# A change to a kernel

A Trainium2 kernel in Tile. Each change is traced through the code before it is run; then its result is given, and at the end why.

## The inputs

From the reference program:

~~~python
D_MODEL = 1024
BATCH = 1
SEQ = 256
DEPTH = 2
GRID_W = 64
CTX_LEN = 256
N_EVEN = (DEPTH + 1) // 2
N_ODD = DEPTH // 2
EPS = 1e-6
A_CH = D_MODEL // 2
CONV_K = 31
B_CH = D_MODEL // 2
B_HEADS = 8
B_HD = B_CH // B_HEADS
CHUNK = 128
IN_E = 2 * A_CH + 2 * B_CH
QK_NOPE = 128
QK_ROPE = 64
V_HD = 128
MLA_HEADS = D_MODEL // V_HD
Q_RANK = 384
KV_RANK = 256
IN_O = Q_RANK + KV_RANK + QK_ROPE
ROPE_AXIS = QK_ROPE // 2
ROPE_FREQS = ROPE_AXIS // 2
ROPE_BASE = 10000.0
Q_BLOCK = 128
ATTN_SCALE = (QK_NOPE + QK_ROPE) ** -0.5
D_FF = 2816
N_EXPERTS = 8
TOP_K = 2
D_EXPERT = 3584
DEPTH_2 = 1
HEAD_DIM = 64
ATTN_SCALE_2 = HEAD_DIM ** -0.5
SWA_HEADS = 8
SWA_KV_HEADS = 2
SWA_WINDOW = 128
SWA_Q = SWA_HEADS * HEAD_DIM
SWA_KV = SWA_KV_HEADS * HEAD_DIM
SSM_WIDTH = 512
SSM_GROUP = 16
SSM_GROUPS = SSM_WIDTH // SSM_GROUP
SSM_STATE = 64
DT_MIN = 0.001
DT_MAX = 0.1
MOBA_HEADS = 8
MOBA_KV_HEADS = 2
MOBA_BLOCK = 256
MOBA_TOPK = 3
MOBA_Q_CHUNK = 64
MOBA_Q = MOBA_HEADS * HEAD_DIM
def setup_inputs(seed=0):
    out = dict(first_inputs(seed))
    for name, value in second_inputs(seed + 1).items():
        if name != "x":
            out[name + "_2"] = value
    return out
def setup_inputs(seed=0):
    import zlib
    import numpy as np
    out = dict(_drawn_inputs(seed))
    spreads = {}
    factors = {'e_conv_b': 8.0,
     'e_ln_a_g': 7.093,
     'e_ln_a_b': 7.167,
     'e_ln_v_g': 8.0,
     'e_ln_v_b': 8.0,
     'e_b_s': 8.0,
     'o_g_q': 8.0,
     'o_g_kv': 8.0,
     'norm_mix_2': 5.911,
     'sinks_2': 77.425,
     'lam_re_2': 64.0,
     'lam_im_2': 37.52,
     'log_step_2': 39.384,
     'b_re_2': 52.28,
     'b_im_2': 53.024,
     'c_re_2': 52.872,
     'c_im_2': 51.68,
     'norm_ffn_2': 8.721,
     'norm_final_2': 22.541}
    for name, (base, spread) in spreads.items():
        noise = np.random.default_rng([zlib.crc32(name.encode()), seed]).standard_normal(out[name].shape)
        drawn = base * np.exp(spread * noise) if base else spread * noise
        out[name] = __import__('jax').numpy.asarray(drawn.astype(out[name].dtype))
    for name, factor in factors.items():
        out[name] = (out[name] * factor).astype(out[name].dtype)
    return out
~~~

## The kernel

This version passes the check below. Parts that the changes do not touch are left out, as marked.

~~~python
import math
from contextlib import ExitStack
from itertools import chain
import numpy as np
import concourse.bass as bass
import concourse.tile as tile
from concourse import mybir
from concourse.bass import ds
F32 = mybir.dt.float32
F32R = mybir.dt.float32r
I32 = mybir.dt.int32
AF = mybir.ActivationFunctionType
ALU = mybir.AluOpType
AX = mybir.AxisListType
ET = mybir.EngineType
# ... lines 16 to 21 left out
        self.at = {}
        self.parts = []
# ... lines 24 to 26 left out
        self.at[name] = (self.n, arr.shape[1])
# ... lines 28 to 38 left out
def pack(inp):
# ... lines 40 to 63 left out
    xs = np.stack([f["x"][0, :128], f["x"][0, 128:], f["ctx"][0, :128], f["ctx"][0, 128:]], axis=1)
# ... lines 65 to 79 left out
    out["eff13"] = np.stack([np.concatenate([blk(w1, slice(c * 128, c * 128 + 128)),
                                             blk(w3, slice(c * 128, c * 128 + 128))], axis=1) for c in range(22)])
    u = []
    for c0, c1 in FF_GROUPS:
        for d in range(2):
            for c in range(c0, c1, 2):
                u.append(blk(w2[c * 128:(c + 2) * 128], slice(d * 512, d * 512 + 512)))
# ... lines 87 to 91 left out
    for cs in (kv, np.arange(384)):
        for h in range(2):
            u.append(blk(w[h * 512:(h + 1) * 512], cs))
# ... lines 95 to 97 left out
    out["ouqn"] = np.stack([np.concatenate(nope[4 * i:4 * i + 4], axis=1) for i in range(2)])
    rp = []
    for c in range(4):
        for pm in (np.arange(64), perm):
            rp.append(blk(w, np.concatenate([2 * c * 192 + 128 + pm, (2 * c + 1) * 192 + 128 + pm])))
    out["ouqr"] = np.stack([np.concatenate(rp[4 * i:4 * i + 4], axis=1) for i in range(2)])
    w = f["o_w_ukv"][0]
    kc = [blk(w, slice(h * 256, h * 256 + 128)) for h in range(8)]
    vc = [blk(w, np.concatenate([np.arange(h * 256 + 128, h * 256 + 256) for h in range(4 * b, 4 * b + 4)]))
          for b in range(2)]
    out["oukv"] = np.stack([np.concatenate(vc, axis=1), np.concatenate(kc, axis=1)])
# ... lines 109 to 113 left out
    moe = np.empty((8, 42, 128, 2048), np.float32)
    for e in range(8):
        for b in range(7):
            cs = slice(b * 512, (b + 1) * 512)
            for z, w in enumerate((w1[e], w3[e])):
                for h in range(2):
                    moe[e, b * 4 + z * 2 + h] = blk(w[h * 512:(h + 1) * 512], cs)
        for u in range(14):
            moe[e, 28 + u] = blk(w2[e][u * 256:(u + 1) * 256])
    out["moe"] = moe
    r8 = np.arange(8, dtype=np.float32)
    tri = (r8[None, :] < r8[:, None]).astype(np.float32)
    out["cmoe"] = np.concatenate([
        np.broadcast_to(tri.reshape(1, 64), (128, 64)), np.broadcast_to(r8, (128, 8)),
# ... lines 128 to 134 stand in the diff
        z = np.zeros((2, 64, 16, 2, 16), np.float32)
        for g in range(2):
            z[g, :, :, g, :] = v[:, g].transpose(1, 0, 2)
        return z.reshape(128, 512)
    out["ssmp"] = np.stack([pad_states(f["b_re_2"][0]), pad_states(f["b_im_2"][0]),
                            pad_states(f["c_re_2"][0].transpose(0, 2, 1)),
                            pad_states(f["c_im_2"][0].transpose(0, 2, 1))], axis=1)
    w = f["w_in_2"][0]
    hd = lambda o, c: np.concatenate([np.arange(o + c * 64, o + c * 64 + 64),
                                      np.arange(o + (c + 4) * 64, o + (c + 4) * 64 + 64)])
    ch = [np.arange(768 + c * 128, 896 + c * 128) for c in range(4)]
    ch += [np.arange(512, 640)] + [hd(0, c) for c in range(4)]
    ch += [np.arange(1792, 1920)] + [hd(1280, c) for c in range(4)]
    out["w2in"] = np.stack([np.concatenate([blk(w, ch[2 * i]), blk(w, ch[2 * i + 1])], axis=1) for i in range(7)]
# ... lines 149 to 155 left out
    for d in range(4):
        u.append(np.concatenate([gch(0, 2 * d), gch(0, 2 * d + 1)], axis=1))
        u.append(np.concatenate([gch(2, 2 * d), gch(2, 2 * d + 1)], axis=1))
        u.append(np.concatenate(two(ws, d) + two(wm, d), axis=1))
    wg = f["w_glu_2"][0]
    for z in range(2):
        u.append(np.concatenate([blk(wg, slice(c * 128 + o, c * 128 + o + 128))
                                 for c in (2 * z, 2 * z + 1) for o in (0, 512)], axis=1))
    for d in range(4):
        u.append(np.concatenate([gch(1, 2 * d), gch(1, 2 * d + 1)], axis=1))
    for d in range(2):
        u.append(np.concatenate(two(wb, 2 * d) + two(wb, 2 * d + 1), axis=1))
    w = f["w_out_2"][0]
    for d in range(2):
        for h in range(2):
            u.append(blk(w[h * 512:(h + 1) * 512], slice(d * 512, d * 512 + 512)))
    out["w2mix"] = np.stack(u)
    w1, w2 = f["w_ff1_2"][0], f["w_ff2_2"][0]
    out["w2ff"] = np.stack([z for i in range(16) for z in (
        np.concatenate([blk(w1, slice(c * 128, c * 128 + 128)) for c in (2 * i, 2 * i + 1)], axis=1),
        blk(w2[i * 256:(i + 1) * 256]))])
    q = np.arange(128, dtype=np.float32)
    own = np.where(q[:, None] >= q[None, :], q[:, None] - q[None, :], np.float32(1e30))
    prev = q[:, None] - q[None, :] + 128
    win = np.where(prev < 128, prev, np.float32(1e30))
    out["dist"] = np.stack([np.concatenate([own, win, own], axis=1), np.concatenate([own, prev, own], axis=1)], axis=1)
    t = np.arange(256)
    pos = np.stack([t // 64, t % 64], axis=1).astype(np.float32)
    inv = (np.float32(10000.0) ** (-np.arange(16, dtype=np.float32) / np.float32(16))).astype(np.float32)
    ang = (pos[:, :, None, None] * inv) * np.ones((1, 1, 2, 1), np.float32)
    cs = np.cos(ang.astype(np.float32)).reshape(256, 64)
    sn = (np.sin(ang.astype(np.float32)) * np.array([-1.0, 1.0], np.float32)[None, None, :, None]).reshape(256, 64)
    out["ropen"] = np.stack([z.reshape(2, 128, 64).transpose(1, 0, 2) for z in (cs, sn)], axis=1)
    out["ropet"] = np.stack([np.concatenate([z.T, z.T], axis=0) for z in (cs, sn)], axis=1)
    return {k: np.ascontiguousarray(v, dtype=np.float32) for k, v in out.items()}
# ... lines 191 to 196 stand in the diff
class K:
    def __init__(self, nc, tc, a, es):
        self.nc, self.tc, self.a, self.es = nc, tc, a, es
        self.spare = None
        self.rings, self.turn = [], 0
    def pool(self, name, bufs=1, **kw):
        return self.es.enter_context(self.tc.tile_pool(name=name, bufs=bufs, **kw))
    def unit(self, src, n=2048):
        if self.spare is not None:
            raw = self.spare()
        else:
            pool, name = self.rings[self.turn % len(self.rings)]
            self.turn += 1
            raw = pool.tile([128, 2048], F32, name=name)
        self.nc.sync.dma_start(raw[:, :n], src)
        return raw
    def split(self, src, n):
        h = self.whl.tile([128, 1024], F32R, name="wh")
        l = self.whl.tile([128, 1024], F32R, name="wl")
        self.nc.scalar.copy(h[:, :n], src)
        self.nc.vector.tensor_sub(l[:, :n], src, h[:, :n].bitcast(F32))
        return h[:, :n], l[:, :n]
    def halves(self, src, n=1024):
        raw = self.unit(src, 2 * n)
        return [self.split(raw[:, h * n:(h + 1) * n], n) for h in range(2)]
    def mm3(self, ps, s, m, first, last):
        mm = self.nc.tensor.matmul
        mm(ps, s[0], m[0], start=first, stop=False)
        mm(ps, s[0], m[1], start=False, stop=False)
        mm(ps, s[1], m[0], start=False, stop=last)
    def rsqrt(self, v, n):
# ... lines 228 to 236 left out
        for _ in range(3):
# ... lines 238 to 255 left out
        for _ in range(3):
# ... lines 257 to 265 left out
    def four(self):
        return ([self.pO.tile([128, 512], F32, name="psO") for _ in range(2)]
                + [self.pA.tile([128, 512], F32, name="psA") for _ in range(2)])
# ... lines 269 to 273 left out
def run(gen, n=None):
    while n is None or n > 0:
        if next(gen, None) is None:
            return
        n = n and n - 1
def ada_part(k, l, i):
    nc, a = k.nc, k.a
    ps = k.pT.tile([128, 512], F32, name="psT")
    for kc in range(8):
        raw = k.unit(a["w_ada"][l, kc * 128:(kc + 1) * 128, i * 2048:(i + 1) * 2048])
# ... lines 284 to 288 left out
    for j in range(4):
        src = a["b_ada"][l, i * 2048 + j * 512:i * 2048 + (j + 1) * 512].unsqueeze(0)
# ... lines 291 to 293 left out
    pt = k.pT.tile([128, 512], F32, name="psT")
# ... lines 295 to 332 left out
        k.nc.vector.tensor_scalar(d, k.ident, rs, None, op0=ALU.mult)
        return d
def mod_T(k, sums, A, B, H, L, by_tile=True):
# ... lines 336 to 340 left out
    for g, d2 in order:
        sl = slice(g * 256, (g + 1) * 256)
        if g not in dg:
            dg[g] = [sums.diag(2 * g + t) for t in range(2)]
        ps = k.pA.tile([128, 512], F32, name="psA")
# ... lines 346 to 351 left out
        for z in range(2):
            d = 2 * d2 + z
            zs = slice(z * 256, (z + 1) * 256)
# ... lines 355 to 362 left out
def layer0_mixer(k):
# ... lines 364 to 374 left out
    w0 = k.halves(a["ein"][0])
# ... lines 376 to 390 left out
            ps = k.pA.tile([128, 512], F32, name="psA") if c else k.pO.tile([128, 512], F32, name="psO")
# ... lines 392 to 401 left out
    for b in (1, 0):
        pss = [k.pA.tile([128, 512], F32, name="psA") for _ in range(2)] + [
            (k.pA if b else k.pO).tile([128, 512], F32, name="psA" if b else "psO") for _ in range(2)]
        for h in range(2):
            raw = k.unit(a["ein"][4 + 2 * b + h])
            for q in range(2):
                w = k.split(raw[:, q * 1024:(q + 1) * 1024], 1024)
                for kk in range(2):
                    kc = h * 4 + q * 2 + kk
                    sl = slice(kk * 512, (kk + 1) * 512)
                    for t in range(4):
                        ts_ = slice(t * 128, (t + 1) * 128)
# ... lines 414 to 436 left out
    pcv = k.pA.tile([128, 512], F32, name="psA")
# ... lines 438 to 446 left out
        sl = slice(t, t + 256)
# ... lines 448 to 466 left out
    at = []
    for t in range(4):
        ps = (k.pO if t % 2 else k.pT).tile([128, 512], F32, name="psO" if t % 2 else "psT")
# ... lines 470 to 480 left out
        ps = k.pT.tile([128, 512], F32, name="psT")
# ... lines 482 to 484 left out
        nc.scalar.activation(s, ps, AF.Silu, scale=lg[:, c:c + 1], bias=lb[:, c:c + 1])
# ... lines 486 to 489 left out
        ps = k.pA.tile([128, 512], F32, name="psA")
# ... lines 491 to 495 left out
        ps = k.pA.tile([128, 512], F32, name="psA")
# ... lines 497 to 500 left out
    def out_part(d, h, pss, tmajor=False):
        raw = k.unit(a["ewout"][2 * d + h])
# ... lines 503 to 508 left out
        for q, kk, t in idx:
            kc = (1 - h) * 4 + q * 2 + kk
            sl = slice(kk * 512, (kk + 1) * 512)
            ts_ = slice(t * 128, (t + 1) * 128)
            k.mm3(pss[t], (catH[:, kc, ts_], catL[:, kc, ts_]), (ws[q][0][:, sl], ws[q][1][:, sl]),
                  h == 0 and q == 0 and kk == 0, h == 1 and q == 1 and kk == 1)
    pss0 = ([k.pO.tile([128, 512], F32, name="psO") for _ in range(2)]
            + [k.pA.tile([128, 512], F32, name="psA") for _ in range(2)])
# ... lines 517 to 520 left out
    pss1 = ([k.pA.tile([128, 512], F32, name="psA") for _ in range(2)]
            + [k.pO.tile([128, 512], F32, name="psO") for _ in range(2)])
# ... lines 523 to 532 left out
def residual(k, t, d, ps, g, sums=True):
    nc = k.nc
    m = k.tmp.tile([128, 512], F32, name="act", bufs=k.nact)
    sl = slice(d * 512, (d + 1) * 512)
# ... lines 537 to 540 left out
def layer0_ffn(k):
# ... lines 542 to 546 left out
    w0 = k.halves(a["eff13"][0])
# ... lines 548 to 555 left out
    for c0, c1 in FF_GROUPS:
        hid = {}
# ... lines 558 to 561 left out
                ps = k.pA.tile([128, 512], F32, name="psA")
# ... lines 563 to 570 left out
            hH = p.tile([128, 512], F32R, name="hidH")
            hL = p.tile([128, 512], F32R, name="hidL")
# ... lines 573 to 578 left out
        last = c1 == FF_GROUPS[-1][1]
        for d in range(2):
# ... lines 581 to 587 left out
            for c, cc, t in idx:
                if c not in ws:
                    raw = k.unit(a["eff2"][un + (c - c0) // 2], 1024)
# ... lines 591 to 595 left out
                ts_ = slice(t * 128, (t + 1) * 128)
# ... lines 597 to 604 left out
    k.nc.scalar.activation(H, ps, AF.Identity, scale=g)
    k.nc.vector.scalar_tensor_tensor(L, ps, g, H.bitcast(F32), op0=ALU.mult, op1=ALU.subtract)
def layer1_attention(k):
# ... lines 608 to 617 left out
    w0 = k.halves(a["owin"][0], 768)
# ... lines 619 to 622 left out
    def w_in(b, ntile, widths):
        pss = [k.pA.tile([128, 512], F32, name="psA") for _ in range(2)]
        if ntile == 4:
            pss += [k.pO.tile([128, 512], F32, name="psO") for _ in range(2)]
        for h in range(2):
            ws = k.halves(a["owin"][2 * b + h], 768) if b + h else w0
            run(ada, 1)
            for q, w in enumerate(ws):
                for kk in range(2):
                    kc = h * 4 + q * 2 + kk
                    for t in range(ntile):
                        sl = slice(kk * 384, kk * 384 + widths[t])
                        ts_ = slice(t * 128, (t + 1) * 128)
# ... lines 636 to 638 left out
    def latent(pss, width, g, name):
# ... lines 640 to 650 left out
        H = p.tile([128, nch, n * 128], F32R, name=name + "H", tag=tag, bufs=2)
        L = p.tile([128, nch, n * 128], F32R, name=name + "L", tag=tag, bufs=2)
        for c in range(nch):
            ps = k.pA.tile([128, 512], F32, name="psA")
# ... lines 655 to 672 left out
    raw = k.unit(a["oukv"][0])
    v = k.big.tile([128, 4, 1024], F32, name="xTH")
    for b in range(2):
        w = k.split(raw[:, b * 1024:(b + 1) * 1024], 1024)
        for t in range(4):
            ps = k.pA.tile([128, 512], F32, name="psA")
            for kc in range(2):
                sl = slice(kc * 512, (kc + 1) * 512)
                ts_ = slice(t * 128, (t + 1) * 128)
                k.mm3(ps, (kvT[0][:, kc, ts_], kvT[1][:, kc, ts_]), (w[0][:, sl], w[1][:, sl]), kc == 0, kc == 1)
            nc.scalar.copy(v[:, t, b * 512:(b + 1) * 512], ps)
    ps = k.pA.tile([128, 512], F32, name="psA")
# ... lines 685 to 688 left out
    raw = k.unit(a["oukv"][1])
# ... lines 690 to 693 left out
            ps = k.pA.tile([128, 512], F32, name="psA")
# ... lines 695 to 700 left out
    for u in range(2):
        raw = k.unit(a["ouqn"][u], 1536)
# ... lines 703 to 705 left out
                ps = k.pA.tile([128, 512], F32, name="psA")
# ... lines 707 to 711 left out
    for u in range(2):
        raw = k.unit(a["ouqr"][u], 1536)
        for b in range(2):
            w = k.split(raw[:, b * 768:(b + 1) * 768], 768)
            ps = k.pA.tile([128, 512], F32, name="psA")
# ... lines 717 to 725 left out
    for c in range(4):
        pts = [p.tile([128, 4, 256], F32, name="PT", bufs=2) for _ in range(2)]
        for qt in range(2):
            qs = slice(qt * 128, (qt + 1) * 128)
            S = [k.pA.tile([128, 512], F32, name="psA") for _ in range(2)]
            for z in range(2):
                nc.tensor.matmul(S[z], qT[:, 2 * c + z, qs], kT[:, 2 * c + z, :], start=True, stop=False)
            for z in range(2):
                zs = slice(z * 64, (z + 1) * 64)
                nc.tensor.matmul(S[z], qr[zs, c, qs], kpT[zs, :], start=False, stop=True)
            for z in range(2):
                P = softmax(k, S[z], ATT_SCALE)
                pt = k.pT.tile([128, 512], F32, name="psT")
# ... lines 739 to 741 left out
        for z in range(2):
            h = 2 * c + z
            po = k.pO.tile([128, 512], F32, name="psO")
# ... lines 745 to 760 left out
    pb = k.pO.tile([128, 512], F32, name="psO")
# ... lines 762 to 765 left out
    pl = [k.pO.tile([128, 512], F32, name="psO") for _ in range(2)]
    for d in range(2):
        pss = [k.pA.tile([128, 512], F32, name="psA") for _ in range(2)]
        for h in range(2):
            raw = k.unit(a["owo"][2 * d + h])
# ... lines 771 to 774 left out
            for q, kk, t in idx:
                kc = h * 4 + q * 2 + kk
                sl = slice(kk * 512, (kk + 1) * 512)
                ts_ = slice(t * 128, (t + 1) * 128)
# ... lines 779 to 798 left out
ALL_ENGINES = [ET.SP, ET.PE, ET.DVE, ET.Activation, ET.Pool]
def moe(k):
    nc, a = k.nc, k.a
    p = k.es.enter_context(k.tc.tile_pool(name="moe", bufs=1))
    cm = k.cm
    tri = cm[:, 0:64].rearrange("p (a b) -> p a b", a=8)
    r8 = cm[:, 64:72]
# ... lines 806 to 811 left out
    def order(v, lead, name):
# ... lines 813 to 816 left out
        b0, b1 = v.unsqueeze(n).to_broadcast(sh), v.unsqueeze(n + 1).to_broadcast(sh)
        nc.vector.tensor_tensor(big, b0, b1, op=ALU.is_gt)
        nc.vector.tensor_tensor(eq, b0, b1, op=ALU.is_equal)
        tr = tri if n == 1 else tri.unsqueeze(1).to_broadcast(sh)
# ... lines 821 to 823 left out
        nc.vector.tensor_reduce(rk, big, axis=AX.X, op=ALU.add)
# ... lines 825 to 829 left out
    ps = k.pA.tile([128, 512], F32, name="psA")
    for i, m in enumerate((U, ones)):
# ... lines 832 to 840 left out
    S0 = p.tile([128, 2, 256], F32R, name="S", bufs=2)
# ... lines 842 to 848 left out
    perm = p.tile([128, 8, 8], F32, name="perm")
    nc.vector.tensor_tensor(perm, er.unsqueeze(1).to_broadcast([128, 8, 8]), r8.unsqueeze(2).to_broadcast([128, 8, 8]),
                            op=ALU.is_equal)
    info = p.tile([128, 24], F32, name="info")
    w2 = p.tile([128, 8, 8], F32, name="permw")
    for i, v in enumerate((r8, pc[:, 2, :])):
        nc.vector.tensor_tensor(w2, perm, v.unsqueeze(1).to_broadcast([128, 8, 8]), op=ALU.mult)
        nc.vector.tensor_reduce(info[:, i * 8:(i + 1) * 8], w2, axis=AX.X, op=ALU.add)
    nc.vector.tensor_tensor(led, info[:, 8:16], caps, op=ALU.subtract)
    nc.vector.tensor_scalar(led, led, 0.0, None, op0=ALU.max)
    nc.vector.tensor_reduce(info[:, 16:17], led, axis=AX.X, op=ALU.max)
    infoi = p.tile([128, 24], I32, name="infoi")
    nc.vector.tensor_copy(infoi[:, 0:17], info[:, 0:17])
    def permuted(v, name):
        out = p.tile(sh3, F32, name=name)
        w = p.tile([128, 2, 8, 8], F32, name="permw2")
        nc.vector.tensor_tensor(w, v.unsqueeze(2).to_broadcast([128, 2, 8, 8]),
                                perm.unsqueeze(1).to_broadcast([128, 2, 8, 8]), op=ALU.mult)
        nc.vector.tensor_reduce(out, w, axis=AX.X, op=ALU.add)
        return out
    posr = permuted(pc[:, 0:2, :], "posr")
    selr = permuted(sel, "selr")
    sel1 = p.tile(sh3, F32, name="sel1")
    sel2 = p.tile(sh3, F32, name="sel2")
    nc.vector.tensor_scalar(sel1, rk, 0.0, None, op0=ALU.is_equal)
    nc.vector.tensor_scalar(sel2, rk, 1.0, None, op0=ALU.is_equal)
    m1 = p.tile([128, 2], F32, name="m1")
    nc.vector.tensor_reduce(m1, lg, axis=AX.X, op=ALU.max)
    lw = p.tile(sh3, F32, name="lw")
    nc.vector.tensor_tensor(lw, lg, sel2, op=ALU.mult)
    m2 = p.tile([128, 2], F32, name="m2")
    nc.vector.tensor_reduce(m2, lw, axis=AX.X, op=ALU.add)
# ... lines 881 to 888 left out
    nc.vector.tensor_tensor(gt, sel1, g1.unsqueeze(2).to_broadcast(sh3), op=ALU.mult)
    nc.vector.tensor_tensor(lw, sel2, e2.unsqueeze(2).to_broadcast(sh3), op=ALU.mult)
    nc.vector.tensor_add(gt, gt, lw)
    gater = permuted(gt, "gater")
    def slots(r, base, out, n=128):
        for t in range(2):
            nc.vector.tensor_scalar(out[:, t, :], iota[:, base:base + n], posr[:, t, r:r + 1], selr[:, t, r:r + 1],
                                    op0=ALU.is_equal, op1=ALU.mult)
    def slots_T(S, name):
        pt = k.pA.tile([128, 512], F32, name="psA")
        for t in range(2):
            nc.tensor.transpose(pt[:, t * 128:(t + 1) * 128], S[:, t, :].bitcast(F32), k.ident)
# ... lines 901 to 918 stand in the diff
        H = p.tile([128, 8, 128], F32R, name=name + "H", bufs=bufs)
        L = p.tile([128, 8, 128], F32R, name=name + "L", bufs=bufs)
        for d in range(0, 8, 4):
            src = xf[:, d:d + 4, z * 128:(z + 1) * 128]
            nc.scalar.copy(H[:, d:d + 4, :], src)
            nc.vector.tensor_sub(L[:, d:d + 4, :], src, H[:, d:d + 4, :].bitcast(F32))
        return H, L
    late = []
    def settle():
        while late:
            late.pop()()
    def expert(r, e, xe, ST, mode="add", extra=None):
        xH, xL = xe
        def src(u):
# ... lines 933 to 944 stand in the diff
                pss = []
                if extra is not None:
                    px = k.pA.tile([128, 512], F32, name="psA")
                for z in range(2):
                    ps = k.pA.tile([128, 512], F32, name="psA")
                    for h in range(2):
                        raw = k.unit(src(b * 4 + z * 2 + h))
                        for q in range(2):
                            w = k.split(raw[:, q * 1024:(q + 1) * 1024], 1024)
                            for kk in range(2):
                                kc = h * 4 + q * 2 + kk
                                sl = slice(kk * 512, (kk + 1) * 512)
                                k.mm3(ps, (xH[:, kc, :], xL[:, kc, :]), (w[0][:, sl], w[1][:, sl]), kc == 0, kc == 7)
                        if extra is not None:
                            for kc in range(4 * h, 4 * h + 4):
                                for j in range(4):
                                    o = (kc % 4) * 512 + j * 128
                                    nc.tensor.matmul(px[32 * j:32 * j + 32, z * 128:(z + 1) * 128], xex[:, kc, :],
                                                     raw[:, o:o + 128], start=(kc == 0), stop=(kc == 7))
                    pss.append(ps)
                s = k.tmp.tile([128, 512], F32, name="act", bufs=k.nact)
                nc.scalar.activation(s, pss[0], AF.Silu)
                m = k.tmp.tile([128, 512], F32, name="act2", tag="act", bufs=k.nact)
                nc.vector.tensor_mul(m, s, pss[1])
                if extra is not None:
                    sx = k.tmp.tile([128, 512], F32, name="actx", tag="act", bufs=k.nact)
                    nc.scalar.activation(sx[:, :128], px[:, 0:128], AF.Silu)
                    nc.vector.tensor_mul(sx[:, 128:256], sx[:, :128], px[:, 128:256])
            settle()
            if b > 0:
                for u in (2 * b - 2, 2 * b - 1):
                    raw = k.unit(src(28 + u))
                    for q in range(2):
                        c = u * 2 + q
                        w = k.split(raw[:, q * 1024:(q + 1) * 1024], 1024)
                        cs = slice((c % 4) * 128, (c % 4) * 128 + 128)
                        for d in range(2):
                            sl = slice(d * 512, (d + 1) * 512)
                            k.mm3(po[d], (hid[0][:, cs], hid[1][:, cs]), (w[0][:, sl], w[1][:, sl]), c == 0, c == 27)
                        if extra is not None:
                            for j in range(4):
                                nc.tensor.matmul(po[2][32 * j:32 * j + 32, 0:256], hid[2][:, 32 * (c % 4):32 * (c % 4) + 32],
                                                 raw[:, q * 1024 + j * 256:q * 1024 + (j + 1) * 256],
                                                 start=(c == 0), stop=(c == 27))
            if b < 7:
                pt = k.pA.tile([128, 512], F32, name="psA")
                for q in range(4):
                    nc.tensor.transpose(pt[:, q * 128:(q + 1) * 128], m[:, q * 128:(q + 1) * 128], k.ident)
                hH = p.tile([128, 512], F32R, name=tag + "H", bufs=2)
                hL = p.tile([128, 512], F32R, name=tag + "L", bufs=2)
                nc.scalar.copy(hH, pt)
                nc.vector.tensor_sub(hL, pt, hH.bitcast(F32))
                hid = [hH, hL]
                if extra is not None:
                    pt = k.pA.tile([128, 512], F32, name="psA")
                    nc.tensor.transpose(pt[:, :128], sx[:, 128:256], k.ident)
                    hx = p.tile([128, 128], F32, name="hxx", bufs=2)
                    nc.vector.tensor_copy(hx, pt[:, :128])
                    hid.append(hx)
                yield True
        oHL = []
        for d in range(2):
            oH = p.tile([128, 512], F32R, name="oH", tag=tag + "H", bufs=2)
            oL = p.tile([128, 512], F32R, name="oL", tag=tag + "L", bufs=2)
            o = po[d]
            if mode == "last":
                o = k.tmp.tile([128, 512], F32, name="og", tag="act", bufs=k.nact)
                nc.vector.tensor_mul(o, po[d], k.gate5[:, d * 512:(d + 1) * 512])
            nc.scalar.copy(oH, o)
            nc.vector.tensor_sub(oL, o, oH.bitcast(F32))
            oHL.append((oH, oL))
        if extra is not None:
            oxs = []
            for d in range(2):
                ox = k.tmp.tile([128, 512], F32, name="ox", tag="act", bufs=k.nact)
                nc.gpsimd.memset(ox, 0.0)
                for j in range(2 * d, 2 * d + 2):
                    js = slice(32 * j, 32 * j + 32)
                    nc.scalar.copy(ox[js, (j % 2) * 256:(j % 2) * 256 + 256], po[2][js, 0:256])
                oxs.append(ox)
        def scatter():
            for d in range(2):
                for t in range(2):
                    sl = slice(d * 512, (d + 1) * 512)
                    ps = k.pA.tile([128, 512], F32, name="psA")
                    ts_ = slice(t * 128, (t + 1) * 128)
                    nc.tensor.matmul(ps, ST[:, ts_], oHL[d][0], start=True, stop=False)
                    nc.tensor.matmul(ps, ST[:, ts_], oHL[d][1], start=False, stop=extra is None)
                    if extra is not None:
                        nc.tensor.matmul(ps, SxT[:, ts_], oxs[d], start=False, stop=True)
                    g = gater[:, t, r:r + 1]
                    if mode == "first":
                        nc.vector.tensor_scalar(k.y[:, t, sl], ps, g, None, op0=ALU.mult)
                    elif mode == "last":
                        nc.vector.scalar_tensor_tensor(k.Xx[:, t, sl], ps, g, k.Xx[:, t, sl], op0=ALU.mult, op1=ALU.add)
# ... lines 1040 to 1045 stand in the diff
        return nc.values_load(infoi[0:1, r:r + 1], engines=[ET.SP], min_val=0, max_val=7)
    def pair(r):
        S = new_S()
        for z in range(2):
# ... lines 1050 to 1068 stand in the diff
    for t in range(2):
# ... lines 1070 to 1097 stand in the diff
        n = 512 if z else 1024
        hl = []
        for part in "HL":
# ... lines 1101 to 1107 stand in the diff
        for j in range(0, n, 512):
            k.w0.append([x[:, j:j + 512] for x in hl])
    run(g)
    settle()
    norms = FinalNorms(k, p)
    norms.compute()
    def spare():
# ... lines 1115 to 1122 stand in the diff
                for z in range(2):
                    slots(r, base, S[:, :, z * 128:(z + 1) * 128])
                xe = parts(gather(S), 0)
                run(expert(r, index(r), xe, slots_T(S[:, :, 0:128], f"STf{r}"), "last"))
                settle()
        norms.compute()
    k.spare = None
    return norms.finish()
class FinalNorms:
    def __init__(self, k, p):
        self.k = k
        self.w = k.y
        self.ss = k.sm.tile([128, 8], F32, name="s12")
        self.dg = p.tile([128, 8, 32], F32, name="dg", tag="xex").rearrange("p a b -> p (a b)")
        self.v1 = [k.sm.tile([128, 1], F32, name="va") for _ in range(2)]
    def compute(self):
        k, nc = self.k, self.k.nc
        sv = self.ss.rearrange("p (s t d) -> p s t d", s=2, t=2)
        for d in range(2):
            sl = slice(d * 512, (d + 1) * 512)
            for s, x in enumerate((k.Xx, self.w)):
                for t in range(2):
                    if s:
                        nc.vector.tensor_mul(x[:, t, sl], k.Xx[:, t, sl], k.fg[:, sl])
                    j = k.tmp.tile([128, 512], F32, name="sq", tag="act", bufs=k.nact)
                    nc.scalar.activation(j, x[:, t, sl], AF.Square, accum_out=sv[:, s, t, d:d + 1])
        for t in range(2):
# ... lines 1150 to 1153 left out
            nc.vector.tensor_scalar(self.dg[:, t * 128:(t + 1) * 128], k.ident, k.inv_rms(v2, 1024), None, op0=ALU.mult)
    def finish(self):
        k = self.k
        for t in range(2):
            k.nc.vector.tensor_scalar(k.Xx[:, t, :], self.w[:, t, :], k.inv_rms(self.v1[t], 1024), None, op0=ALU.mult)
        return self.w, [self.dg[:, t * 128:(t + 1) * 128] for t in range(2)]
def softmax(k, S, scale):
    nc = k.nc
    mx = k.sm.tile([128, 1], F32, name="smx")
    nc.vector.reduce_max(mx, S, axis=AX.X)
    nm = k.sm.tile([128, 1], F32, name="snm")
    nc.vector.tensor_scalar(nm, mx, -scale, None, op0=ALU.mult)
    P = k.tmp.tile([128, 512], F32, name="P", tag="act", bufs=k.nact)
    sm = k.sm.tile([128, 1], F32, name="ssum")
    nc.scalar.activation(P, S, AF.Exp, scale=scale, bias=nm, accum_out=sm)
# ... lines 1169 to 1255 left out
        for _ in range(2):
            yield True
    for z, u in enumerate(us):
        ps = k.pA.tile([128, 512], F32, name="psA")
# ... lines 1260 to 1274 left out
def ssm_table(k, cw, i0, n):
    nc = k.nc
    t = [k.tmp.tile([128, 1024], F32, name=nm, tag="xn", bufs=k.nxn) for nm in ("tabC", "tabS", "tabm")]
    C, S, m0 = [v.rearrange("p (i t) -> p i t", i=n) for v in t]
# ... lines 1279 to 1296 left out
def ssm_scan(k, uT):
# ... lines 1298 to 1303 left out
    late = []
    def output():
        c, i, h, py = late.pop()
# ... lines 1307 to 1311 left out
    for c in range(4):
        py = k.pY.tile([128, 512], F32, name="psY")
        for i in range(4):
# ... lines 1315 to 1325 left out
            px = k.pX.tile([128, 512], F32, name="psX")
# ... lines 1327 to 1346 left out
def alibi_attention(k, q, kT, v, dist, h0, sinks, oH, oL):
    nc = k.nc
    for c in range(4):
        po = k.pO.tile([128, 512], F32, name="psO")
        Ss = [k.pS.tile([128, 512], F32, name="psS") for _ in range(2)]
        for qt in range(2):
            for z in range(2):
                zs = slice(z * 64, z * 64 + 64)
                o, n = (0, 128) if qt == 0 else (128, 256)
                nc.tensor.matmul(Ss[z][:, o:o + n], q[zs, c, qt * 128:(qt + 1) * 128], kT[zs, :n], start=True, stop=True)
        for z in range(2):
# ... lines 1358 to 1363 left out
            parts = (slice(0, 128), slice(128, 384))
# ... lines 1365 to 1382 left out
            pt = k.pS.tile([128, 512], F32, name="psS")
# ... lines 1384 to 1388 left out
            zs = slice(z * 64, z * 64 + 64)
# ... lines 1390 to 1394 left out
def second_block(k, W, dg, out):
# ... lines 1396 to 1398 left out
    hx = (xH, xL)
# ... lines 1400 to 1416 left out
    def fetch():
        src = next(seq, None)
# ... lines 1419 to 1427 left out
        for kc in range(n):
            w, sl = qs[kc // 4], slice(kc % 4 * 128, (kc % 4 + 1) * 128)
            k.mm3(ps, (w[0][:, sl], w[1][:, sl]), (m[0][:, kc, :], m[1][:, kc, :]), kc == 0, kc == n - 1)
    def pair(qs, m):
        ps = psG()
        n = len(qs) // 2
        for half in range(2):
            chunk(ps[:, half * 256:(half + 1) * 256], qs[half * n:(half + 1) * n], m)
        return ps
    with ExitStack() as es:
# ... lines 1438 to 1451 left out
        def values():
            ws = load()
            pss = [k.pO.tile([128, 512], F32, name="psO") for _ in range(2)]
            for kc in range(8):
                w = ws[kc // 4]
                sl = slice((kc % 4) * 256, (kc % 4 + 1) * 256)
                for t in range(2):
                    ts_ = slice(t * 128, (t + 1) * 128)
# ... lines 1460 to 1540 left out
        for d in range(2):
            pss = [(k.pS if d else k.pO).tile([128, 512], F32, name="psS" if d else "psO") for _ in range(2)]
            for h in range(2):
# ... lines 1544 to 1547 left out
                for q, kk, t in idx:
                    kc = h * 4 + q * 2 + kk
                    sl = slice(kk * 512, (kk + 1) * 512)
                    ts_ = slice(t * 128, (t + 1) * 128)
# ... lines 1552 to 1557 left out
    with ExitStack() as es:
        k.es = es
        p = k.pool("ff2", 6)
        po = [[k.pO.tile([128, 512], F32, name="psO") for _ in range(2)],
              [k.pS.tile([128, 512], F32, name="psS") for _ in range(2)]]
        hid = {}
        def ff1(u):
# ... lines 1565 to 1568 left out
            H = p.tile([128, 512], F32R, name="fH")
            L = p.tile([128, 512], F32R, name="fL")
# ... lines 1571 to 1573 left out
        def ff2(u):
            ws = load()
            H, L = hid.pop(u)
# ... lines 1577 to 1593 left out
        for t in range(2):
            rows = []
            for d in range(2):
# ... lines 1597 to 1599 left out
                rows.append(p.tile([128, 512], F32, name="row", tag="fH"))
# ... lines 1601 to 1606 left out
def build(nc, tc, a, o):
    with ExitStack() as es0:
# ... lines 1609 to 1613 left out
        k.wraw = k.pool("wraw", 5)
# ... lines 1615 to 1617 left out
        k.Xx = k.const.tile([128, 2, 1024], F32, name="Xx")
        k.cols = k.const.tile([128, a["cols"].shape[1]], F32, name="colst")
        k.ident = k.const.tile([128, 128], F32, name="identt")
# ... lines 1621 to 1651 left out
        with ExitStack() as es1:
# ... lines 1653 to 1659 left out
            extra = k.pool("wraw2", MOE_RING - 5)
# ... lines 1661 to 1688 left out
~~~

## The check

Each version is built for the chip and then run in the instruction-level simulator with its race detector on. The run must end, and the outputs must be finite and agree with the reference within bounds. A version can fail by a data race, a semaphore race, a deadlock, NaN or inf, wrong values, a read of memory that it has not written, or a refusal by the build. The simulator fills memory that was never written with NaN and refuses most reads of bytes that still belong to an earlier tile. Tile gives a tile its slot at its first write; tiles of one tag take their slots in the order in which the code first writes them, while other ready work may be reordered; a deadlock over slots is found when the kernel is built. The race detector takes semaphore waits and drains, with what follows from them, as order. Queue order serves between TensorE's matmuls and transposes, except in the row-tile case below; on another engine it does not order a compute instruction's write after an earlier compute instruction's read, whatever the distance. It also counts as data races, when nothing orders them, two engines on one PSUM bank and 32-partition quadrant, reads included; two matmuls from different row tiles of one tiling mode into one bank and quadrant; and two Pool instructions in which different Q7 cores both read or both write the same 16 partitions, the cores being counted from each operand's start partition. A wait on an engine's compute instruction covers its earlier compute instructions. Most reads of SBUF or PSUM bytes last written under another tensor's name are refused, padding included.

## Change 1, to the kernel above

~~~diff
--- before.py
+++ after.py
@@ -128,7 +128,7 @@
         np.triu(np.ones((128, 128), np.float32), 1), np.ones((128, 128), np.float32),
         np.broadcast_to(np.arange(288, dtype=np.float32), (128, 288)),
         np.broadcast_to((r8 == FIRST) * np.float32(1024), (128, 8)),
-        np.broadcast_to(np.where(r8 == 1, CAP1, 128).astype(np.float32), (128, 8))], axis=1)
+        np.broadcast_to(np.array([base_of(r) for r in range(8)], np.float32), (128, 8))], axis=1)
     out["rowf"] = np.stack([f["final_g"], f["norm_final_2"]])
     def pad_states(v):
         v = np.asarray(v, np.float32).reshape(16, 2, 64, 16)
@@ -191,6 +191,10 @@
 FIRST = 0
 MOE_RING = 6
 CAP1 = 160
+SMALL = (5, 6, 7)
+LAST = 7
+def base_of(r):
+    return CAP1 if r == 1 else 64 if r in SMALL else 128
 FF2_ORDER = [0, 2] + [u for i in range(2, 16) for u in (2 * i, 2 * i - 3)] + [29, 31]
 CONV_PE = 14
 FF_GROUPS = ((0, 8), (8, 16), (16, 22))
@@ -901,18 +905,18 @@
         ST = p.tile([128, 256], F32R, name=name, tag="ST", bufs=4)
         nc.scalar.copy(ST, pt[:, :256])
         return ST
-    def gather(S):
-        xf = p.tile([128, 8, 256], F32, name="xf")
+    def gather(S, n=256, name="xf"):
+        xf = p.tile([128, 8, n], F32, name=name)
         for d2 in range(4):
             ps = k.pA.tile([128, 512], F32, name="psA")
             for z in range(2):
                 d = d2 * 2 + z
-                zs = slice(z * 256, (z + 1) * 256)
-                n = 0
+                zs = slice(z * n, (z + 1) * n)
+                i = 0
                 for x in (xnH, xnL):
                     for t in range(2):
-                        nc.tensor.matmul(ps[:, zs], x[:, t, d * 128:(d + 1) * 128], S[:, t, :], start=(n == 0), stop=(n == 3))
-                        n += 1
+                        nc.tensor.matmul(ps[:, zs], x[:, t, d * 128:(d + 1) * 128], S[:, t, :n], start=(i == 0), stop=(i == 3))
+                        i += 1
                 nc.scalar.activation(xf[:, d, :], ps[:, zs], AF.Identity, scale=A[:, d, 0:1], bias=B[:, d, 0:1])
         return xf
     def parts(xf, z, name="xe", bufs=2):
@@ -933,12 +937,11 @@
             if isinstance(e, int):
                 return a["moe"][e, u]
             return a["moe"][ds(e, 1), u].rearrange("o p c -> (o p) c")
-        tag = "hx" if extra is not None else "hid"
+        tag = "hid"
         if extra is not None:
             xex, SxT = extra
-            po = [k.pX.tile([128, 512], F32, name="psX") for _ in range(3)]
-        else:
-            po = [k.pO.tile([128, 512], F32, name="psO") for _ in range(2)]
+        pool, name = (k.pO, "psO") if r == 0 else (k.pX, "psX")
+        po = [pool.tile([128, 512], F32, name=name) for _ in range(2 if extra is None else 3)]
         hid = None
         for b in range(8):
             if b < 7:
@@ -1040,6 +1043,66 @@
                     else:
                         nc.vector.scalar_tensor_tensor(k.y[:, t, sl], ps, g, k.y[:, t, sl], op0=ALU.mult, op1=ALU.add)
         late.append(scatter)
+    def small_expert(r, e, xf, i, Sd, mode="add"):
+        def src(u):
+            return a["moe"][ds(e, 1), u].rearrange("o p c -> (o p) c")
+        xs = slice(i * 64, (i + 1) * 64)
+        po = k.pO.tile([128, 512], F32, name="psO")
+        hid = None
+        for b in range(8):
+            if b < 7:
+                px = k.pA.tile([128, 512], F32, name="psA")
+                for z in range(2):
+                    for h in range(2):
+                        raw = k.unit(src(b * 4 + z * 2 + h))
+                        for kk in range(4):
+                            kc = 4 * h + kk
+                            for t in range(2):
+                                o = kk * 512 + t * 256
+                                nc.tensor.matmul(px[64 * t:64 * t + 64, z * 256:(z + 1) * 256], xf[:, kc, xs],
+                                                 raw[:, o:o + 256], start=(kc == 0), stop=(kc == 7))
+                m = k.tmp.tile([128, 512], F32, name="act", bufs=k.nact)
+                nc.scalar.activation(m[:, 0:256], px[:, 0:256], AF.Silu)
+                nc.vector.tensor_mul(m[:, 256:512], m[:, 0:256], px[:, 256:512])
+            settle()
+            if b > 0:
+                for u in (2 * b - 2, 2 * b - 1):
+                    raw = k.unit(src(28 + u))
+                    for q in range(2):
+                        c = u * 2 + q
+                        w = hid[:, (c % 2) * 128 + (c % 4) // 2 * 64:(c % 2) * 128 + (c % 4) // 2 * 64 + 64]
+                        for t in range(2):
+                            o = q * 1024 + t * 512
+                            nc.tensor.matmul(po[64 * t:64 * t + 64, :], w, raw[:, o:o + 512], start=(c == 0), stop=(c == 27))
+            if b < 7:
+                pt = k.pA.tile([128, 512], F32, name="psA")
+                for q in range(2):
+                    nc.tensor.transpose(pt[:, q * 128:(q + 1) * 128], m[:, 256 + q * 128:256 + (q + 1) * 128], k.ident)
+                hid = p.tile([128, 256], F32, name="hids", bufs=2)
+                nc.scalar.copy(hid, pt[:, :256])
+                yield True
+        o = po
+        if mode == "last":
+            o = k.tmp.tile([128, 512], F32, name="og", tag="act", bufs=k.nact)
+            for t in range(2):
+                ts_ = slice(64 * t, 64 * t + 64)
+                nc.vector.tensor_mul(o[ts_, :], po[ts_, :], k.gate5[ts_, t * 512:(t + 1) * 512])
+        oH = p.tile([128, 512], F32R, name="oH", tag="hidH", bufs=2)
+        oL = p.tile([128, 512], F32R, name="oL", tag="hidL", bufs=2)
+        nc.scalar.copy(oH, o)
+        nc.vector.tensor_sub(oL, o, oH.bitcast(F32))
+        def scatter():
+            for d in range(2):
+                for t in range(2):
+                    sl = slice(d * 512, (d + 1) * 512)
+                    ps = k.pA.tile([128, 512], F32, name="psA")
+                    ts_ = slice(d * 256 + t * 128, d * 256 + (t + 1) * 128)
+                    nc.tensor.matmul(ps, Sd[:, ts_], oH, start=True, stop=False)
+                    nc.tensor.matmul(ps, Sd[:, ts_], oL, start=False, stop=True)
+                    g = gater[:, t, r:r + 1]
+                    y = k.Xx if mode == "last" else k.y
+                    nc.vector.scalar_tensor_tensor(y[:, t, sl], ps, g, y[:, t, sl], op0=ALU.mult, op1=ALU.add)
+        late.append(scatter)
     def new_S():
         return p.tile([128, 2, 256], F32R, name="S", bufs=2)
     def index(r):
@@ -1050,19 +1113,35 @@
             slots(r + z, 0, S[:, :, z * 128:(z + 1) * 128])
         xf = gather(S)
         return [(xf, z, slots_T(S[:, :, z * 128:(z + 1) * 128], f"ST{r + z}")) for z in range(2)]
-    todo = {}
-    def ready(r):
-        if r not in todo:
-            todo.update(zip((r, r + 1), pair(r)))
-        xf, z, ST = todo[r]
-        return parts(xf, z), ST
+    def smalls():
+        S = new_S()
+        for i, r in enumerate(SMALL):
+            slots(r, 0, S[:, :, i * 64:(i + 1) * 64], 64)
+        xf = gather(S, 64 * len(SMALL), "xs")
+        out = []
+        for i in range(len(SMALL)):
+            Sd = p.tile([128, 2, 2, 64], F32R, name="Sd", tag="Sx")
+            for t in range(2):
+                nc.vector.tensor_copy(Sd[:, t], S[:, t, i * 64:(i + 1) * 64].bitcast(F32).unsqueeze(1).to_broadcast([128, 2, 64]))
+            pt = k.pA.tile([128, 512], F32, name="psA")
+            for t in range(2):
+                nc.tensor.transpose(pt[:, t * 128:(t + 1) * 128],
+                                    Sd[:, t].rearrange("p j s -> p (j s)").bitcast(F32), k.ident)
+            Z = p.tile([128, 512], F32R, name="Sz", tag="Sz" if SMALL[i] == LAST else "hxH",
+                       bufs=1 if SMALL[i] == LAST else 2)
+            nc.gpsimd.memset(Z.bitcast(F32), 0.0)
+            for d in range(2):
+                d_ = slice(64 * d, 64 * d + 64)
+                nc.scalar.copy(Z[d_, d * 256:(d + 1) * 256], pt[d_, :256])
+            out.append((xf, i, Z))
+        return out
     xe = parts(gather(S0), 0)
     g = expert(0, FIRST, xe, slots_T(S0[:, :, 0:128], "ST0"), "first")
-    run(g, 5)
+    run(g, 4)
     S = new_S()
     slots(1, 0, S, 256)
     xf = gather(S)
-    xe = parts(xf, 0, "xx", 1)
+    xe = parts(xf, 0)
     xex = p.tile([128, 8, 32], F32, name="xex")
     nc.vector.tensor_copy(xex, xf[:, :, 128:160])
     Sx = p.tile([128, 2, 4, 32], F32R, name="Sx")
@@ -1070,28 +1149,38 @@
         nc.vector.tensor_copy(Sx[:, t], S[:, t, 128:160].bitcast(F32).unsqueeze(1).to_broadcast([128, 4, 32]))
     SxT = slots_T(Sx.rearrange("p t j s -> p t (j s)"), "SxT")
     STx = slots_T(S[:, :, 0:128], "ST1")
-    gx = expert(1, index(1), xe, STx, "add", (xex, SxT.bitcast(F32)))
-    n = 0
-    for r in range(2, 8):
-        xe, ST = ready(r)
-        run(g)
-        g = expert(r, index(r), xe, ST, "last" if r == 7 else "add")
+    todo = {1: expert(1, index(1), xe, STx, "add", (xex, SxT.bitcast(F32)))}
+    run(g, 1)
+    for r, made in zip(SMALL, smalls()):
+        todo[r] = small_expert(r, index(r), *made, "last" if r == LAST else "add")
+    run(g)
+    pairs = {}
+    def start(r):
+        if r in (2, 3, 4):
+            if r not in pairs:
+                pairs.update(zip((r, r + 1), pair(r)))
+            xf, z, ST = pairs[r]
+            todo[r] = expert(r, index(r), parts(xf, z), ST)
+    for one, other in ((1, 5), (2, 6), (3, None), (4, 7)):
+        start(one)
         for b in range(7):
-            run(g, 1)
-            n += 1
-            if n % 5 == 3:
-                run(gx, 1)
-            if r == 7 and b == 0:
-                for t in range(2):
-                    nc.vector.tensor_mul(k.y[:, t, :], k.y[:, t, :], k.gate5)
-                    nc.vector.tensor_add(k.Xx[:, t, :], k.Xx[:, t, :], k.y[:, t, :])
-        if r == 5:
+            run(todo[one], 1)
+            if other is not None and (other != LAST or b > 1):
+                run(todo[other], 1)
+        if one == 3:
             k.gate5 = gate_rows(k, 1, 5, 0)
             k.fg = k.tmp.tile([128, 1024], F32, name="fgr", tag="xn", bufs=k.nxn)
             nc.gpsimd.dma_start(k.fg, a["rowf"][0:1, :].to_broadcast([128, 1024]))
-        if r == 6:
-            run(gx)
-            over = nc.values_load(infoi[0:1, 16:17], engines=ALL_ENGINES, min_val=0, max_val=256)
+        run(todo[one])
+        if other not in (None, LAST):
+            run(todo[other])
+    over = nc.values_load(infoi[0:1, 16:17], engines=ALL_ENGINES, min_val=0, max_val=256)
+    run(todo[LAST], 1)
+    for t in range(2):
+        nc.vector.tensor_mul(k.y[:, t, :], k.y[:, t, :], k.gate5)
+        nc.vector.tensor_add(k.Xx[:, t, :], k.Xx[:, t, :], k.y[:, t, :])
+    run(todo[LAST], 1)
+    g = todo[LAST]
     raw = k.unit(a["w2in"][0])
     k.w0 = []
     for z in range(3):
@@ -1101,7 +1190,7 @@
             if z:
                 hl.append(p.tile([128, 512], F32R, name="w0" + part, tag="hx" + part, bufs=2))
             else:
-                hl.append(p.tile([128, 8, 128], F32R, name="w0" + part, tag="xx" + part, bufs=1).rearrange("p d s -> p (d s)"))
+                hl.append(p.tile([128, 8, 128], F32R, name="w0" + part, tag="xe" + part, bufs=2).rearrange("p d s -> p (d s)"))
         o = (0, 1024, 1536)[z]
         nc.scalar.copy(hl[0], raw[:, o:o + n])
         nc.vector.tensor_sub(hl[1], raw[:, o:o + n], hl[0].bitcast(F32))
@@ -1115,8 +1204,8 @@
         return p.tile([128, 8, 256], F32, name="spare", tag="xf").rearrange("p a b -> p (a b)")
     k.spare = spare
     with k.tc.If(over > 0):
-        for r in range(4):
-            base = CAP1 if r == 1 else 128
+        for r in (0, 1, 2, 3) + SMALL:
+            base = base_of(r)
             cnt = nc.values_load(infoi[0:1, 8 + r:9 + r], engines=ALL_ENGINES, min_val=0, max_val=256)
             with k.tc.If(cnt > base):
                 S = new_S()
~~~

### Trace

1. Hunks in order.
- The last 8 columns of `cmoe` become `base_of(r)`.
- `SMALL`, `LAST` and `base_of` are new constants and a function.
- `gather` gets a width `n` and a name; its counter becomes `i`.
- `expert` always uses tag `hid`; `po` is psO for r=0, else psX.
- `small_expert` is new: px and pt in psA, one psO, `hids`, and oH/oL in tags hidH/hidL.
- `smalls` replaces `ready`: one `S`, tile `xs` [128,8,192], `Sd` in tag Sx, `Z` in hxH or Sz.
- `xx` becomes `xe`, and the schedule becomes pairs (1,5), (2,6), (3,-), (4,7).
- w0's first part moves to tag xe.
- The overflow loop covers ranks 0-3 and 5-7.

2. Capacities. The bases are 128, 160, 128, 128, 128, 64, 64, 64. Does leaving rank 4 out of the overflow loop lose tokens? There are 512 assignments, and FIRST is moved to the front by the 1024 column, so rank r≥1 holds at most 512/r. Rank 4 holds at most 128, its base. Rank 5 holds at most 102, rank 7 at most 73; both exceed 64 and both are in the loop. One extra pass reaches 64+128=192, enough. Rank 1 reaches 160+128=288, the width of `iota`. `led` subtracts `caps`, whose defining line is left out; the column layout in `cmoe` is unchanged. Consistent.

3. `gather` with n=192. `zs` is 0:192, then 192:384, inside one bank of 512. Each z runs i=0..3, start at 0 and stop at 3. The z=1 start clears the bank's bits, but the z=0 sum is complete and its data stays. `S` columns 0:192 are all written by three `slots(..., 64)` calls; 192:256 are not read. No unwritten read here.

4. Small first layer. `px[64 * t:64 * t + 64, z * 256:(z + 1) * 256]` takes kc=4h+kk, o=kk*512+t*256. The unit holds four 128-row chunks of 512 columns, so row 64t+s holds feature b*512+t*256+j. With t interleaved inside one bank, does the t=1 start erase t=0's partial sum? M=64 at partitions 0 and 64 covers quadrants 0-1 and 2-3. The Trainium skill's PSUM page says a first matmul clears only the quadrants it writes, so t=0 survives. The z=1 group starts after kc=7 of z=0. All operands use 128 rows, so no row tiles arise.

5. Small second layer. Transposing `m[:, 256 + q * 128:...]` places feature t*256+q*128+p at `hid` column q*128+t*64+s. For c=0,1,2,3 the code reads columns 0, 128, 64, 192: (q,t) = (0,0), (1,0), (0,1), (1,1), features 0, 128, 256, 384. Correct. b=1 uses c=0..3, b=4 uses 12..15, b=7 uses 24..27, each with the previous trip's `hid`. `po[64t+s]` holds output half t. Start at c=0 is per t, in separate quadrants.

6. Scatter matrix. `Sd[:, t]` doubles the 64 slots; its transpose gives pt[64j+s, t*128+p]. `Z[d_, d*256:(d+1)*256]` keeps half d; the rest is the memset's zero. Scatter slice d*256+t*128 then picks only rows 64d..64d+63 of oH, half d. The values are right. `nc.gpsimd.memset(Z.bitcast(F32), 0.0)` covers all 128 partitions, so no NaN enters, and the copies on ScalarE overlap it under one tile, which Tile orders. The three memsets all start at partition 0, so each Q7 core keeps its own partitions. Would the build object to float32-written zeros read as F32R by the matmul? The Trainium skill does not say; this stays open as a small risk.

7. Operand rules. `tensor_mul(m[:, 256:512], m[:, 0:256], px[:, 256:512])` has one PSUM input; so does `tensor_mul(o[ts_, :], po[ts_, :], k.gate5[...])`, with equal start partitions; so does the oL subtraction. The PSUM page's limit of one PSUM tensor input for VectorE is kept. GpSimd touches SBUF only.

8. Slots of hidH (2). Expert 1 ends with two oH held. `run(todo[5])` is then at b=7, and it calls `settle()` before writing its own oH, so scatter 1 frees both. Then expert 2's b=0 settles scatter 5 before its hH. Expert 3 ends with two; expert 4's b=0 settles first. Expert 4 ends with two; `run(todo[LAST], 1)` settles. Small experts keep `hid` in `hids`, 2 slots. No cycle.

9. Other tags. hxH: Z5, Z6, then w0 z=1,2, after scatters 5 and 6 have been emitted (6 in expert 3's b=0). Sz: Z7 alone. ST (4): ST0, SxT, ST1, ST2, ST3 needs ST0 free, and it was read in the first trip of expert 1; ST4 and ST5 come after scatters 1 and 2. xeH (2): experts 0, 1, 2, 3, 4, then w0, each start following the end of the one two before. In the overflow, one xe slot remains and its experts run one after another. xf (1): rank 1's is read by `parts` and `xex` before pair(2); pair(2)'s by parts of 2 and 3 before pair(4). Sx (1): each Sd is read by its two transposes before the next. All release in code order.

10. PSUM pools. Expert 0 holds both psO until `run(g)` ends, before any small expert's first write. Experts 1 (3 psX), 2, 3, 4 (2 each) follow one another; small ones need one psO at a time. `gate_rows` is called with expert 3 holding two psX and psO free, fewer than before. Its body is left out.

11. Sums. Scatter 0 writes `k.y` in expert 1's first trip, before any add. For (4,7), rank 7 runs at b=2..6, five trips. `run(todo[4])` appends scatter 4; `run(todo[LAST], 1)` settles it; only then is `k.y` scaled by `gate5` and added to `Xx`. Another trip makes seven, then `run(g)` and `settle()` add rank 7 to `Xx` already gated. `gate5` exists since pair 3. Nothing is lost or gated twice.

12. Space. Added: xs 6 KiB, hids 2, Sz 2; removed xx 4+4 KiB. Net +2 KiB per partition; the total cannot be formed from the printed lines. Four or five index registers now live at once on SP; the printed lines show no limit.

13. Weighing. Indices, flags, slots and order close. The riskiest new access is the F32R matmul read of `Z`, its bytes being covered by the memset plus the two copies. What remains is a build refusal over that dtype, over space or over registers. The forecast is a pass.

Verdict before the run: it passes the check (chance of passing: 75 in 100).

### Result

The version deadlocked.

~~~text
DeadlockException: Deadlock detected!
Tile raw_22743 (needed by I-22744, InstDMACopy from kernel.py::215) is waiting for a slot of tag 'raw' (without tag= or offset=, a tile's tag is its name) of pool 'wraw' (bufs=5); all of that tag's slots are held by raw_22285, raw_22345, raw_22432, raw_22518, raw_22602.
Tile xeH_14163 (needed by I-14097, BassTileConditionalBlock from kernel.py::1206) is waiting for a slot of tag 'xeH' (without tag= or offset=, a tile's tag is its name) of pool 'moe' (bufs=2); only 1 of that tag's slots is held (by w0H_13992), but this control-flow block can't start until as many are free as its body uses.
If the tiles on a line above must be live at the same time, raise bufs= for their tag or give some of them another tag.
  line 1774, in kernel: with tile.TileContext(nc) as tc:
~~~

## Trying a fix

The second line of the message holds the fault. The block at 1206 is `with k.tc.If(over > 0):`; each `parts(gather(S), 0)` in it writes `xeH`, seven ranks in turn, so the body uses both slots of that tag (bufs=2). One is held by w0H_13992, and `k.w0` is made for `second_block`, after the block. Neither can go first. The change moved w0's first part from `xx` to `xe`; `xeL` has the same slip. The five held `raw` tiles are likely later weights queued behind the block. The repair tried here needs 8 KiB of homes outside the body's tags. `xs` has 6 KiB and `Sz` 2 KiB, neither used in the body: three and one pieces of 512. "Both are read until rank 7's last scatter" holds here, so the load and copies are placed after `run(g)` and `settle()`; earlier, a waiting `raw` could hold a slot of the ring beside rank 7's weights. Restoring `xx` would add 8 KiB.

~~~diff
--- before.py
+++ after.py
@@ -1182,21 +1182,21 @@
     run(todo[LAST], 1)
     g = todo[LAST]
+    run(g)
+    settle()
     raw = k.unit(a["w2in"][0])
     k.w0 = []
-    for z in range(3):
-        n = 512 if z else 1024
-        hl = []
-        for part in "HL":
-            if z:
-                hl.append(p.tile([128, 512], F32R, name="w0" + part, tag="hx" + part, bufs=2))
-            else:
-                hl.append(p.tile([128, 8, 128], F32R, name="w0" + part, tag="xe" + part, bufs=2).rearrange("p d s -> p (d s)"))
-        o = (0, 1024, 1536)[z]
-        nc.scalar.copy(hl[0], raw[:, o:o + n])
-        nc.vector.tensor_sub(hl[1], raw[:, o:o + n], hl[0].bitcast(F32))
-        for j in range(0, n, 512):
-            k.w0.append([x[:, j:j + 512] for x in hl])
-    run(g)
-    settle()
+    wa = p.tile([128, 3, 512], F32R, name="w0a", tag="xs")
+    wb = p.tile([128, 512], F32R, name="w0b", tag="Sz", bufs=1)
+    for z in range(4):
+        if z == 0:
+            hl = [wa[:, 0, :], wa[:, 1, :]]
+        elif z == 1:
+            hl = [wa[:, 2, :], wb[:, :]]
+        else:
+            hl = [p.tile([128, 512], F32R, name="w0" + part, tag="hx" + part, bufs=2) for part in "HL"]
+        o = z * 512
+        nc.scalar.copy(hl[0], raw[:, o:o + 512])
+        nc.vector.tensor_sub(hl[1], raw[:, o:o + 512], hl[0].bitcast(F32))
+        k.w0.append([x[:, 0:512] for x in hl])
     norms = FinalNorms(k, p)
     norms.compute()
~~~

No w0 tile stays in a tag that the conditional body writes, so both `xeH` and both `xeL` slots come free before it. Slot sizes do not grow: 3 x 2 KiB fill `xs`, 2 KiB fill `Sz`. The four entries of `k.w0` keep their columns and order. Moving the load shifts the ring turn of rank 7's last weights, which looks harmless. What weighs most is a later race or value fault in the small experts that the deadlock hid. Chance of passing: 71 in 100.

The patched version passed the check.

The run confirms that no slot deadlock remains and that space and values hold; the patched version was not run on a chip. The patch cures the fault and keeps the change. It places the `w2in` load and copies after rank 7's end in the code, where the change had them before rank 7's last trip. "Both are read until rank 7's last scatter" is false of `xs`: its last readers are the `px` matmuls; only `Sz` lasts that long. The ring turn and `second_block`'s use rest on left-out lines.

## Why change 1 failed

The deciding rule is in the message: a control-flow block cannot start until as many slots of a tag are free as its body uses. A tile that is written before the block and read after it takes a slot away for the whole block.

In the kernel before the change, the first part of `w0` took the tag `xx`, which it shared only with rank 1's operands, and no call in the block used that tag.

On a chip. The build stops while the instructions are being ordered, so no program exists and nothing reaches a chip.

The trace in hindsight. Step 9 went wrong: "In the overflow, one xe slot remains and its experts run one after another." It found the exact slot count, then assumed that serial experts inside the block could share the single remaining slot, as in straight-line code. It did not ask whether the block as a whole can start.

The printed code showed the conflict: `w0` in `tag="xe" + part`, written before `with k.tc.If(over > 0):` and kept in `k.w0`, and a body that makes several `xe` tiles under `bufs=2`. Everything inside an `If` is scheduled as one unit, so slots must be available at its entry; the message states the exact rule.

Step 8's "No cycle" speaks of the `hid` tags only. Step 9's "All release in code order" and step 13's "slots ... close" inherit the error, and step 13's leftover risks (dtype, space, registers) were not the fault. The patched version keeps `Z` as it was and passed, so the doubt of step 6 is settled for this check. The arithmetic of steps 2 and 12, net +2 KiB included, recounts correctly, and the patch adds nothing to that total.

To carry over. When a tile that lives across a control-flow block, such as a Tile `If`, has a tag that the block's body also uses, count the slots free at the block's entry against all that the body uses; serial use inside the body does not lower the need to one.
